# A change to a kernel

A Trainium2 kernel in Tile. Each change is traced through the code before it is run; then its result is given, and at the end why.

## The inputs

From the reference program:

~~~python
D_MODEL = 2048
BATCH = 1
SEQ = 256
DEPTH = 1
CHUNK = 64
N_META = 16
Q_BLOCK = 128
EPS = 1e-6
D_SSM = D_MODEL // 2
SSM_GROUP = 16
N_SSM_GROUPS = D_SSM // SSM_GROUP
SSM_STATE = 64
DT_MIN = 1e-3
DT_MAX = 1e-1
MLA_HEADS = 8
QK_NOPE = 128
QK_ROPE = 64
V_HEAD = 128
Q_LORA = 512
KV_LORA = 256
D_ATTN = MLA_HEADS * V_HEAD
ROPE_BASE = 10000.0
D_MIX = D_SSM + D_ATTN
D_IN = D_SSM + Q_LORA + KV_LORA + QK_ROPE
D_FF = 5504
CONV_W = 3
kernel_name = "hybrid_s5_mla_convffn_block"
_first_inputs = setup_inputs
_narrow_inputs = setup_inputs
~~~

The reference program's inputs, by name, type and shape:

~~~text
x: float32 [1, 256, 2048]
meta_tokens: float32 [16, 2048]
mix_norm: float32 [1, 2048]
w_in: float32 [1, 2048, 1856]
lam_re: float32 [1, 64, 64]
lam_im: float32 [1, 64, 64]
log_dt: float32 [1, 64]
b_re: float32 [1, 64, 64, 16]
b_im: float32 [1, 64, 64, 16]
c_re: float32 [1, 64, 16, 64]
c_im: float32 [1, 64, 16, 64]
d_skip: float32 [1, 1024]
w_glu: float32 [1, 1024, 1024]
b_glu: float32 [1, 1024]
q_a_norm: float32 [1, 512]
w_q_b: float32 [1, 512, 1536]
kv_a_norm: float32 [1, 256]
w_kv_b: float32 [1, 256, 2048]
out_norm_ssm: float32 [1, 1024]
out_norm_attn: float32 [1, 1024]
w_out: float32 [1, 2048, 2048]
ffn_norm: float32 [1, 2048]
w_up: float32 [1, 2048, 11008]
conv_w: float32 [1, 3, 5504]
conv_b: float32 [1, 5504]
w_down: float32 [1, 5504, 2048]
final_norm: float32 [2048]
~~~

## The kernel

This version passes the check below.

~~~python
import math
import numpy as np
import concourse.bass as bass
import concourse.tile as tile
from concourse import mybir
from concourse.masks import make_identity
F32 = mybir.dt.float32
F32R = mybir.dt.float32r
BF16 = mybir.dt.bfloat16
I32 = mybir.dt.int32
AF = mybir.ActivationFunctionType
ALU = mybir.AluOpType
AX = mybir.AxisListType
PSUM = bass.MemoryType.PSUM
P = 128
RAW_BUFS = 4
SPLIT_BUFS = 3
D = 2048
KT = D // P
SEQ = 256
META = 16
L = SEQ + META
T0 = META - 2
TG = L - T0
DS = 1024
ST = DS // P
QL = 512
KVL = 256
H = 8
NOPE = 128
ROPE = 64
VH = 128
FF = 5504
FT = FF // P
EPS = 1e-6
SCALE = 1.0 / math.sqrt(NOPE + ROPE)
NEG = -1.0e30
G = 64
C = 16
NQ = G // 2
Q = 4
NJ = L // Q
NT = G // 4
J0 = T0 // Q
NS = NJ - J0
TS = Q * NS
VEC = {}
_o = 0
for _n, _w in (("mix", 16), ("ffn", 16), ("fin", 16), ("qa", 4), ("kva", 2), ("ossm", 8),
               ("oattn", 8), ("bglu", 8), ("cw0", FT), ("cw1", FT), ("cw2", FT), ("cb", FT)):
    VEC[_n] = _o
    _o += _w
NV = _o
TWO_PI_A = 6.28125
TWO_PI_B = float((np.array([2 * math.pi - TWO_PI_A], np.float32).view(np.uint32) & np.uint32(0xFFFFF000)).view(np.float32)[0])
TWO_PI_C = float(np.float32(2 * math.pi - TWO_PI_A - TWO_PI_B))
MAGIC = 12582912.0
LN2_A = 0.693359375
LN2_B = math.log(2.0) - LN2_A
CB = 8
class Stream:
    def __init__(self, nc, pool, src):
        self.nc, self.pool, self.src = nc, pool, src
        self.total = src.shape[0]
        self.loaded, self.split, self.left, self.n = [], [], [], 0
        self.done, self.plain = 0, 29
    def load(self):
        n = self.n
        self.n += 1
        raw = self.pool.tile([P, CB, P], F32, name=f"raw{n}", tag="raw", bufs=RAW_BUFS)
        for i in range(2 if n == 0 else 1):
            part = slice(4 * i, 4 * i + 4) if n == 0 else slice(0, CB)
            dma = self.nc.sync.dma_start(out=raw[:, part].rearrange("p a b -> p (a b)"),
                                         in_=self.src[n][:, part.start * P:part.stop * P])
            self.last = dma.ins
        self.loaded.append(raw)
    def ahead(self, n):
        nc = self.nc
        while len(self.split) < n:
            if not self.loaded:
                if self.n == self.total:
                    return
                self.load()
            raw = self.loaded.pop(0)
            if len(self.split) + self.done < self.plain:
                self.split.append((raw, raw))
                continue
            wh = self.pool.tile([P, CB, P], F32R, name="wh", tag="wh", bufs=SPLIT_BUFS)
            wl = self.pool.tile([P, CB, P], F32R, name="wl", tag="wl", bufs=SPLIT_BUFS)
            nc.scalar.copy(out=wh, in_=raw)
            self.last_lo = nc.vector.tensor_tensor(out=wl, in0=raw, in1=wh.bitcast(F32), op=ALU.subtract).ins
            self.split.append((wh, wl))
    def chunk(self):
        self.ahead(1)
        self.done += 1
        return self.split.pop(0)
    def blocks(self, n):
        k = 0
        while k < n:
            if not self.left:
                wh, wl = self.chunk()
                self.left = [(wh[:, i], wl[:, i]) for i in range(CB)]
                self.ahead(self.look)
            m = min(len(self.left), n - k)
            part, self.left = self.left[:m], self.left[m:]
            yield k, part
            k += m
            self.tick((0.44 if self.done <= self.plain else 0.33) * m)
    def gemm_plain(self, ps, xs, start=True, stop=True):
        n = len(xs)
        for k, part in self.blocks(n):
            for i, (w, _) in enumerate(part):
                self.nc.tensor.matmul(ps, lhsT=w, rhs=xs[k + i], start=start and k + i == 0,
                                      stop=stop and k + i == n - 1)
    def gemm(self, ps, xs, start=True, stop=True):
        pe, n = self.nc.tensor, len(xs)
        for k, part in self.blocks(n):
            for i, (wh, wl) in enumerate(part):
                xh, xl = xs[k + i]
                pe.matmul(ps, lhsT=wh, rhs=xh, start=start and k + i == 0, stop=False)
                pe.matmul(ps, lhsT=wh, rhs=xl, start=False, stop=False)
            for i, (wh, wl) in enumerate(part):
                pe.matmul(ps, lhsT=wl, rhs=xs[k + i][0], start=False, stop=stop and k + i == n - 1)
    def gemm_half(self, ps, xs):
        for k, part in self.blocks(CB):
            for i, (w, _) in enumerate(part):
                for e in range(2):
                    self.nc.tensor.matmul(ps[64 * e:64 * e + 64], lhsT=w[:, 64 * e:64 * e + 64], rhs=xs[2 * (k + i) + e],
                                          start=k + i == 0, stop=k + i == CB - 1)
    def gemm_wide(self, ps, xs):
        pe, n = self.nc.tensor, len(xs)
        def heads(k, part):
            for i, (wh, wl) in enumerate(part):
                pe.matmul(ps, lhsT=wh, rhs=xs[k + i], start=k + i == 0, stop=k + i == n - 1)
        def tails(k, part):
            for i, (wh, wl) in enumerate(part):
                pe.matmul(ps[:, 0], lhsT=wl, rhs=xs[k + i][:, 0], start=False, stop=False)
        for k, part in self.blocks(n):
            for f in (heads, tails) if k == 0 else (tails, heads):
                f(k, part)
def body(tc, nc, A, out, dbg=None):
    from contextlib import ExitStack, nullcontext
    v, s, pe, gp = nc.vector, nc.scalar, nc.tensor, nc.gpsimd
    def dump(name, ap):
        if dbg and name in dbg:
            nc.sync.dma_start(out=dbg[name], in_=ap)
    with ExitStack() as top:
        const = top.enter_context(tc.tile_pool(name="const", bufs=1))
        wpool = top.enter_context(tc.tile_pool(name="wpool", bufs=1))
        pmm = top.enter_context(tc.tile_pool(name="pmm", bufs=1, space=PSUM))
        W = Stream(nc, wpool, A["w_stream"])
        def ps_mm(name):
            return pmm.tile([P, 512], F32, name=name, tag="mm", bufs=2)
        def ps_ax(name, tag="sc"):
            return pmm.tile([P, 512], F32, name=name, tag=tag, bufs=2)
        vec = const.tile([P, NV], F32, name="vec")
        hT = const.tile([P, KT, L], F32, name="hT")
        prm = const.tile([P, 3, NQ], F32, name="prm")
        BC = const.tile([P, 2, 2, NQ, C], F32, name="BC", tag="BC")
        Bp, Cp = BC[:, 0], BC[:, 1]
        dsk = const.tile([P, NT // 2, 2, C], F32, name="dsk")
        rot = const.tile([P, 2, L], F32, name="rot")
        def load(dst, src):
            nc.sync.dma_start(out=dst, in_=src)
        def load_h(k0, k1):
            load(hT[:, k0:k1, :], A["hT"][:, k0:k1, :])
        W.load()
        nc.scalar.dma_start(out=vec[:, 0:KT], in_=A["vecs"][:, 0:KT])
        load_h(0, 2)
        load_h(2, 4)
        W.load()
        load_h(4, 8)
        W.load()
        load(prm, A["ssm_lam"])
        W.load()
        load_h(8, 12)
        W.load()
        load_h(12, 16)
        W.load()
        def col(name, k):
            o = VEC[name] + k
            return vec[:, o:o + 1]
        ones = const.tile([P, P], F32, name="ones")
        v.memset(ones, 1.0)
        wm = ps_ax("warm")
        for _ in range(11):
            pe.matmul(wm[:, 0:P], lhsT=ones, rhs=ones, start=True, stop=True)
        ident = const.tile([P, P], F32, name="ident")
        make_identity(nc, ident)
        mq = const.tile([1, P], BF16, name="mq")
        gp.memset(mq, 0.0)
        gp.memset(mq[:, 0:64], 1.0)
        mneg = const.tile([1, 64], BF16, name="mneg")
        gp.memset(mneg, NEG)
        chains = []
        def tick(us):
            for c in list(chains):
                c[1] -= us
                while c[1] <= 0 and c in chains:
                    more = next(c[0], None)
                    if more is None:
                        chains.remove(c)
                    else:
                        c[1] += more
        def start(chain, us=0.0):
            chains.append([chain, us])
        def drain():
            while chains:
                tick(1.0)
        W.tick, W.look = tick, 0
        def rstd_cols(acc, n, width, nt, name, by_root=False):
            nb = width // nt
            ps = ps_ax(f"ps_{name}")
            for b in range(nb):
                pe.matmul(ps[0:nt, b:b + 1], lhsT=acc[:, b * nt:(b + 1) * nt], rhs=ones[:, 0:1],
                          start=True, stop=True)
            def tiny(i, dt=F32):
                return const.tile([P, 4], dt, name=f"{i}_{name}", tag=f"rs_{i}", bufs=2)[0:nt, 0:nb]
            m, y, z, y0 = tiny("m"), tiny("y"), tiny("z"), tiny("y0", I32)
            v.tensor_scalar(out=m, in0=ps[0:nt, 0:nb], scalar1=1.0 / n, scalar2=EPS, op0=ALU.mult, op1=ALU.add)
            if by_root:
                s.activation(out=z, in_=m, func=AF.Sqrt)
                v.reciprocal(out=y, in_=z)
                src = y
            else:
                v.tensor_scalar(out=y0, in0=m.bitcast(I32), scalar1=-0.5, scalar2=1597463007.0,
                                op0=ALU.mult, op1=ALU.add)
                src = y0.bitcast(F32)
            for _ in range(1 if by_root else 3):
                v.tensor_tensor(out=z, in0=src, in1=m, op=ALU.mult)
                v.scalar_tensor_tensor(out=z, in0=z, scalar=-0.5, in1=src, op0=ALU.mult, op1=ALU.mult)
                v.scalar_tensor_tensor(out=y, in0=z, scalar=1.5, in1=src, op0=ALU.add, op1=ALU.mult)
                src = y
            return y
        def rstd(acc, n, width, nt, name, got, wait=5.0, urgent=False):
            r = const.tile([P, L], F32, name=f"r_{name}", tag="rs_r", bufs=2)[:, :width]
            got.append(r)
            with tc.high_priority() if urgent else nullcontext():
                y = rstd_cols(acc, n, width, nt, name)
            yield wait
            with tc.high_priority() if urgent else nullcontext():
                ps = ps_ax(f"pb_{name}")
                for b in range(width // nt):
                    pe.matmul(ps[:, b * nt:(b + 1) * nt], lhsT=y[:, b:b + 1].to_broadcast([nt, P]),
                              rhs=ident[0:nt, 0:nt], start=True, stop=True)
                s.copy(out=r, in_=ps[:, :width])
        def preload(func, after):
            d = const.tile([1, 1], F32, name="tbl", tag="tbl")
            s.activation(out=d, in_=after, func=func)
        def square_add(acc, x, width, first, eng=v):
            sq = const.tile([P, L], F32, name="sq", tag="sq", bufs=2)[:, :width]
            s.activation(out=acc if first else sq, in_=x, func=AF.Square)
            if not first:
                eng.tensor_tensor(out=acc, in0=acc, in1=sq, op=ALU.add)
        MUL, ADD, SUB = ALU.mult, ALU.add, ALU.subtract
        def tt(o, a, b, op):
            v.tensor_tensor(out=o, in0=a, in1=b, op=op)
        mix = top.enter_context(ExitStack())
        s5x = ExitStack()
        s5 = s5x.enter_context(tc.tile_pool(name="s5", bufs=1))
        att = mix.enter_context(tc.tile_pool(name="att", bufs=1, side="right"))
        hgx = ExitStack()
        hgp = hgx.enter_context(tc.tile_pool(name="hg", bufs=1, side="right"))
        hg = hgp.tile([P, KT, L], F32, name="hg")
        u = s5.tile([P, ST, Q, NJ], F32, name="u", tag="u_nat")
        u4 = s5.tile([P, NT, 2, NJ], F32, name="u4", tag="u4")
        acc = const.tile([P, L], F32, name="ss_h", tag="ss", bufs=2)
        first = [ps_mm("pz0"), ps_mm("pz1"), ps_ax("pz2", "pt"), ps_ax("pz3", "pt")]
        for kq in range(4):
            ks = range(4 * kq, 4 * kq + 4)
            for k in ks:
                s.activation(out=hg[:, k], in_=hT[:, k], func=AF.Copy, scale=col("mix", k))
            for m in range(4):
                W.gemm_plain(first[m][:, :L], [hg[:, k] for k in ks], start=kq == 0, stop=kq == 3)
                square_add(acc, hT[:, 4 * kq + m], L, kq + m == 0, gp)
            if kq == 1:
                for t_, src in ((Bp, "ssm_b"), (Cp, "ssm_c")):
                    with tc.issue_after(W.last):
                        load(t_, A[src])
        got = []
        start(rstd(acc, D, L, 68, "h", got, 10.0, True), 4.0)
        def z_tile(m, ps):
            c0 = T0 if 8 <= m < 12 else 0
            (W.gemm_plain if m < 14 else W.gemm_half)(ps[:, :L - c0], [hg[:, k, c0:] for k in range(KT)])
            return ps
        first.append(z_tile(4, ps_ax("pz4", "py")))
        first.append(z_tile(5, ps_ax("pz5", "py")))
        load(vec[:, KT:], A["vecs"][:, KT:])
        load(dsk, A["ssm_d"])
        load(rot, A["rot"])
        drain()
        r0 = got[0]
        def small(name):
            return s5.tile([P, NQ], F32, name=name)
        def exp_exact(o, x, tag):
            xc, k, r, p = small(f"xc{tag}"), small(f"k{tag}"), small(f"rr{tag}"), small(f"pp{tag}")
            v.tensor_scalar(out=xc, in0=x, scalar1=-87.0, scalar2=89.0, op0=ALU.max, op1=ALU.min)
            v.tensor_scalar(out=k, in0=xc, scalar1=1.0 / math.log(2.0), scalar2=MAGIC, op0=MUL, op1=ADD)
            v.tensor_scalar(out=k, in0=k, scalar1=MAGIC, scalar2=None, op0=SUB)
            v.scalar_tensor_tensor(out=r, in0=k, scalar=-LN2_A, in1=xc, op0=MUL, op1=ADD)
            v.scalar_tensor_tensor(out=r, in0=k, scalar=-LN2_B, in1=r, op0=MUL, op1=ADD)
            v.tensor_scalar(out=p, in0=r, scalar1=1.0 / 5040.0, scalar2=None, op0=MUL)
            for f in (720.0, 120.0, 24.0, 6.0, 2.0, 1.0):
                v.scalar_tensor_tensor(out=p, in0=p, scalar=1.0 / f, in1=r, op0=ADD, op1=MUL)
            v.tensor_scalar(out=p, in0=p, scalar1=1.0, scalar2=None, op0=ADD)
            ki = s5.tile([P, NQ], I32, name=f"ki{tag}")
            v.tensor_scalar(out=ki, in0=k, scalar1=127.0, scalar2=8388608.0, op0=ADD, op1=MUL)
            tt(o, p, ki.bitcast(F32), MUL)
        lre, lim, ldt = prm[:, 0, :], prm[:, 1, :], prm[:, 2, :]
        dt_ = small("dt_")
        exp_exact(dt_, ldt, "d")
        mag, ar, ai = small("mag"), small("ar"), small("ai")
        tt(ar, lre, dt_, MUL)
        tt(ai, lim, dt_, MUL)
        n_, sn, cs = small("n_"), small("sn"), small("cs")
        v.tensor_scalar(out=n_, in0=ai, scalar1=1.0 / (2 * math.pi), scalar2=MAGIC, op0=MUL, op1=ADD)
        v.tensor_scalar(out=n_, in0=n_, scalar1=MAGIC, scalar2=None, op0=SUB)
        for c_ in (TWO_PI_A, TWO_PI_B, TWO_PI_C):
            v.scalar_tensor_tensor(out=ai, in0=n_, scalar=-c_, in1=ai, op0=MUL, op1=ADD)
        v.tensor_scalar(out=ai, in0=ai, scalar1=-3.1415925, scalar2=3.1415925, op0=ALU.max, op1=ALU.min)
        s.activation(out=sn, in_=ai, func=AF.Sin)
        s.activation(out=cs, in_=ai, func=AF.Sin, scale=0.5)
        preload(AF.Exp, cs[0:1, 0:1])
        exp_exact(mag, ar, "m")
        tt(cs, cs, cs, MUL)
        v.tensor_scalar(out=cs, in0=cs, scalar1=-2.0, scalar2=1.0, op0=MUL, op1=ADD)
        pw = s5.tile([P, 2, NQ, 5], F32, name="pw")
        gp.memset(pw[:, 0, :, 0:1], 1.0)
        gp.memset(pw[:, 1, :, 0:1], 0.0)
        a1r, a1i = small("a1r"), small("a1i")
        tt(a1r, mag, cs, MUL)
        tt(a1i, mag, sn, MUL)
        x1, x2 = small("x1"), small("x2")
        v.tensor_copy(out=pw[:, 0, :, 1], in_=a1r)
        v.tensor_copy(out=pw[:, 1, :, 1], in_=a1i)
        for k in (2, 3, 4):
            tt(x1, pw[:, 0, :, k - 1], a1r, MUL)
            tt(x2, pw[:, 1, :, k - 1], a1i, MUL)
            tt(pw[:, 0, :, k], x1, x2, SUB)
            tt(x1, pw[:, 0, :, k - 1], a1i, MUL)
            tt(x2, pw[:, 1, :, k - 1], a1r, MUL)
            tt(pw[:, 1, :, k], x1, x2, ADD)
        A4, A8, A16 = (s5.tile([P, 2, 2, NQ], F32, name=n) for n in ("A4", "A8", "A16"))
        gp.tensor_copy(out=A4[:, 0, 0], in_=pw[:, 0, :, 4])
        gp.tensor_copy(out=A4[:, 1, 0], in_=pw[:, 1, :, 4])
        pr_, pi_ = pw[:, 0, :, 4], pw[:, 1, :, 4]
        for a_ in (A8, A16):
            tt(x1, pr_, pr_, MUL)
            tt(x2, pi_, pi_, MUL)
            tt(a_[:, 0, 0], x1, x2, SUB)
            tt(x1, pr_, pi_, MUL)
            v.tensor_scalar(out=a_[:, 1, 0], in0=x1, scalar1=2.0, scalar2=None, op0=MUL)
            pr_, pi_ = a_[:, 0, 0], a_[:, 1, 0]
        for a_ in (A4, A8, A16):
            gp.tensor_copy(out=a_[:, 0, 1], in_=a_[:, 0, 0])
            gp.tensor_scalar(out=a_[:, 1, 1], in0=a_[:, 1, 0], scalar1=-1.0, scalar2=None, op0=MUL)
        den, cr, ci = small("den"), small("cr"), small("ci")
        tt(x1, lre, lre, MUL)
        tt(x2, lim, lim, MUL)
        tt(den, x1, x2, ADD)
        v.reciprocal(out=den, in_=den)
        nr = small("nr")
        v.tensor_scalar(out=nr, in0=a1r, scalar1=1.0, scalar2=None, op0=SUB)
        tt(x1, nr, lre, MUL)
        tt(x2, a1i, lim, MUL)
        tt(x1, x1, x2, ADD)
        tt(cr, x1, den, MUL)
        tt(x1, a1i, lre, MUL)
        tt(x2, nr, lim, MUL)
        tt(x1, x1, x2, SUB)
        tt(ci, x1, den, MUL)
        Bb = s5.tile([P, 2, NQ, C], F32, name="Bb")
        t1 = s5.tile([P, NQ, C], F32, name="t1", tag="U")
        crb = cr.unsqueeze(2).to_broadcast([P, NQ, C])
        cib = ci.unsqueeze(2).to_broadcast([P, NQ, C])
        tt(Bb[:, 0], Bp[:, 0], crb, MUL)
        tt(t1, Bp[:, 1], cib, MUL)
        tt(Bb[:, 0], Bb[:, 0], t1, SUB)
        tt(Bb[:, 1], Bp[:, 1], crb, MUL)
        tt(t1, Bp[:, 0], cib, MUL)
        tt(Bb[:, 1], Bb[:, 1], t1, ADD)
        v.tensor_scalar(out=Cp[:, 1], in0=Cp[:, 1], scalar1=-1.0, scalar2=None, op0=MUL)
        X = s5.tile([P, 2064], F32, name="X", tag="xl")[:, 0:2048].rearrange("p (b t r s i c) -> p b t r s i c",
                                                                          b=2, t=4, r=2, s=2, i=Q)
        lin = hgp.tile([P, 8, 2, 2, P], F32, name="lin")
        R = s5.tile([P, 2, NJ // 2, 2, 8], F32, name="R", tag="R")
        S = s5.tile([P, NJ, 2, NQ], F32, name="S", tag="S")
        Y = s5.tile([P, NQ, 2, Q, C], F32, name="Y", tag="Y")
        def products(a, bb, qs, n):
            ar_, ai_ = (x.unsqueeze(3).to_broadcast([P, 8, n, C]) for x in a)
            br_, bi_ = (bb[:, c_, qs].unsqueeze(2).to_broadcast([P, 8, n, C]) for c_ in range(2))
            T = s5.tile([P, 4, 8, n, C], F32, name="U", tag="U")
            T = [T[:, i] for i in range(4)]
            tt(T[0], br_, ar_, MUL)
            tt(T[1], bi_, ai_, MUL)
            tt(T[2], br_, ai_, MUL)
            tt(T[3], bi_, ar_, MUL)
            return T
        def ssm_y(b):
            qs = slice(8 * b, 8 * b + 8)
            T = products([pw[:, c_, qs, 0:Q] for c_ in range(2)], Cp, qs, Q)
            tt(Y[:, qs, 0], T[0], T[1], ADD)
            tt(Y[:, qs, 1], T[3], T[2], SUB)
        def ssm_spread():
            for x in range(8):
                t_lo, s2, g2 = x // 4, x // 2 % 2, x % 2
                for i in range(Q):
                    r = 64 * s2 + C * i
                    (nc.sync, nc.scalar)[i % 2].dma_start(out=u4[r:r + C, t_lo::2, g2, :], in_=u[C * x:C * x + C, :, i, :])
        def ssm_x(b):
            qs, X_ = slice(8 * b, 8 * b + 8), X[:, b % 2]
            T = products([pw[:, c_, qs, 4:0:-1] for c_ in range(2)], Bb, qs, 4)
            T = [t_.rearrange("p (t s) i c -> p t s (i c)", s=2) for t_ in T]
            Xv = X_.rearrange("p t r s i c -> p t r s (i c)")
            tt(Xv[:, :, 0], T[0], T[1], SUB)
            tt(Xv[:, :, 1], T[2], T[3], ADD)
            for e in range(2):
                pt = ps_ax(f"ptx{b}{e}", "pt")
                for t in range(2):
                    for c_ in range(2):
                        o_ = P * (2 * t + c_)
                        pe.transpose(pt[:, o_:o_ + P], X_[:, 2 * e + t, c_].rearrange("p s i c -> p (s i c)"), ident)
                s.copy(out=lin[:, 2 * b + e].rearrange("p t r n -> p (t r n)"), in_=pt)
        def ssm_in(b):
            ps = [ps_ax(f"psin{b}_{s2}", "py") for s2 in range(2)]
            for t in range(2):
                for c_ in range(2):
                    o_ = NJ * (2 * t + c_)
                    for s2 in range(2):
                        for g2 in range(2):
                            k_, n_ = slice(64 * s2, 64 * s2 + 64), slice(64 * g2, 64 * g2 + 64)
                            pe.matmul(ps[s2][n_, o_:o_ + NJ], lhsT=lin[k_, b, t, c_, n_], rhs=u4[k_, 2 * b + t, g2, :],
                                      start=True, stop=True)
            for s2 in range(2):
                s.copy(out=S[:, :, :, 4 * b + s2:4 * b + 4:2].rearrange("p j r t -> p t r j"),
                       in_=ps[s2][:, :4 * NJ].rearrange("p (t r j) -> p t r j", t=2, r=2))
        def ssm_pairs(b):
            qs = slice(4 * b, 4 * b + 8)
            for step, a_ in ((2, A4), (4, A8)):
                n = NJ // step
                to = S[:, step - 1::step, :, qs]
                for r in range(2):
                    tt(R[:, r, :n], S[:, step // 2 - 1::step, :, qs],
                       a_[:, r, :, qs].unsqueeze(1).to_broadcast([P, n, 2, 8]), MUL)
                tt(to, to, R[:, 0, :n], ADD)
                tt(to, to, R[:, 1, :n, ::-1], ADD)
        def ssm_scan():
            for j in range(7, NJ - 1, 4):
                pr_ = s5.tile([P, 2, 2, NQ], F32, name="pr_", tag="pr_", bufs=2)
                tt(pr_, S[:, j - 4].unsqueeze(1).to_broadcast([P, 2, 2, NQ]), A16, MUL)
                tt(S[:, j], S[:, j], pr_[:, 0], ADD)
                tt(S[:, j], S[:, j], pr_[:, 1, ::-1], ADD)
                yield 1.0
            F = s5.tile([P, 2, 8, 2, NQ], F32, name="F", tag="U")
            for lo, step, a_ in ((5, 4, A8), (2, 2, A4)):
                js = range(lo, NJ - 1, step)
                for j in js[::8]:
                    n = min(8, len(range(j, NJ - 1, step)))
                    hi = j + (n - 1) * step + 1
                    E, h_ = S[:, j:hi:step], step // 2
                    for r in range(2):
                        tt(F[:, r, :n], S[:, j - h_:hi - h_:step], a_[:, r].unsqueeze(1).to_broadcast([P, n, 2, NQ]), MUL)
                    tt(E, E, F[:, 0, :n], ADD)
                    tt(E, E, F[:, 1, :n, ::-1], ADD)
                    yield 3.0
        def rotate(dst, src, c0, w_):
            sw = att.tile([P, L], F32, name="sw", tag="sw", bufs=2)[:, :w_]
            for blk in range(4):
                a_, b_ = 32 * blk, 32 * (blk ^ 1)
                s.copy(out=sw[b_:b_ + 32], in_=src[a_:a_ + 32])
            tt(sw, sw, rot[:, 1, c0:c0 + w_], MUL)
            tt(dst, src, rot[:, 0, c0:c0 + w_], MUL)
            tt(dst, dst, sw, ADD)
        def norm_split(acc, src, n, width, feat, gname, hi, lo, tag, pace=0.0):
            got = []
            yield from rstd(acc, feat, width, {L: 68, TG: 86, TS: 65}[width], tag, got)
            r_ = got[0]
            for k in range(n):
                with tc.issue_after(W.last_lo) if pace else nullcontext():
                    v.scalar_tensor_tensor(out=src[:, k], in0=src[:, k], scalar=col(gname, k), in1=r_,
                                           op0=MUL, op1=MUL)
                if hi is not None:
                    s.copy(out=hi[:, k], in_=src[:, k])
                    tt(lo[:, k], src[:, k], hi[:, k].bitcast(F32), SUB)
                if pace:
                    yield pace
        def new_acc(tag, width):
            return const.tile([P, L], F32, name=f"ss_{tag}", tag="ss", bufs=2)[:, :width]
        def kernel_products(t):
            if t == 0:
                pk.extend(ps_ax(f"pk{g2}", "pt") for g2 in range(2))
            for s2 in range(2):
                q, r = 2 * t + s2, 32 * (2 * (t % 2) + s2)
                for c_ in range(2):
                    for g2 in range(2):
                        k_ = slice(64 * g2, 64 * g2 + 64)
                        pe.matmul(pk[g2][r:r + 32, 64 * (t // 2):64 * (t // 2) + 64],
                                  lhsT=Bb[k_, c_, 2 * t:2 * t + 2, :].rearrange("p s c -> p (s c)"),
                                  rhs=Y[k_, q, c_].rearrange("p k c -> p (k c)"), start=c_ == 0, stop=c_ == 1,
                                  tile_position=(64 * g2, r))
        def kernel_blocks():
            ks = s5.tile([P, NT // 2, 2, Q * C], F32, name="ks", tag="R")
            for g2 in range(2):
                src = pk[g2].rearrange("p (t k) -> p t k", k=Q * C)
                tt(ks[:, :, g2, 0:C], src[:, :, 0:C], dsk[:, :, g2], ADD)
                s.copy(out=ks[:, :, g2, C:], in_=src[:, :, C:])
            li.append(s5.tile([P, NT // 2, 2, P], F32, name="li0", tag="xl"))
            li.append(const.tile([P, NT // 2, 2, P], F32, name="li1", tag="BC"))
            for t_lo in range(2):
                gp.memset(li[t_lo], 0.0)
                for s2 in range(2):
                    r = 32 * (2 * t_lo + s2) + C * s2
                    for i in range(Q):
                        w_ = C * (Q - i)
                        o_ = 64 * s2 + C * i
                        load(li[t_lo][o_:o_ + C, :, :, o_:o_ + w_].rearrange("p t g n -> p (t g) n"),
                             ks[r:r + C, :, :, 0:w_].rearrange("p t g n -> p (t g) n"))
        pk, li = [], []
        W.look = SPLIT_BUFS - 1
        qa = att.tile([P, 4, TG], F32, name="qa", tag="qa")
        kva = att.tile([P, 2, L], F32, name="kva", tag="kva")
        kr = att.tile([P, L], F32, name="kr")
        qahl = att.tile([P, 2, 4, TG], F32R, name="qahl", tag="ybh")
        for m in range(15):
            c0 = T0 if 8 <= m < 12 else 0
            w_ = L - c0
            ps = first[m] if m < len(first) else z_tile(m, ps_mm(f"pz{m}"))
            dst = u[:, m] if m < 8 else qa[:, m - 8] if m < 12 else kva[:, m - 12] if m < 14 else kr
            if m < 8:
                tt(dst, ps[:, :L].rearrange("p (j i) -> p i j", i=Q), r0.rearrange("p (j i) -> p i j", i=Q), MUL)
            else:
                tt(dst, ps[:, :w_], r0[:, c0:], MUL)
            if m == 14:
                sw = att.tile([P, L], F32, name="sw", tag="sw", bufs=2)
                for e in range(2):
                    s.copy(out=sw[64 * e:64 * e + 64], in_=kr[64 - 64 * e:128 - 64 * e])
                tt(kr, kr, sw, ADD)
            if 8 <= m < 14:
                lo_ = 8 if m < 12 else 12
                if m == lo_:
                    acc = new_acc(f"z{m}", w_)
                square_add(acc, dst, w_, m == lo_)
            if m == 11:
                start(norm_split(acc, qa, 4, TG, QL, "qa", qahl[:, 0], qahl[:, 1], "qa"), 4.0)
            if m == 13:
                kvhl = att.tile([P, 2, 2, L], F32R, name="kvhl", tag="qa")
                kvh, kvl = kvhl[:, 0], kvhl[:, 1]
                start(norm_split(acc, kva, 2, L, KVL, "kva", kvh, kvl, "kva"), 4.0)
            if m == 5:
                ssm_x(0)
                ssm_x(1)
            if m == 6:
                ssm_x(2)
                ssm_x(3)
            if m in (7, 8):
                ssm_y(2 * (m - 7))
                ssm_y(2 * (m - 7) + 1)
            if m == 7:
                ssm_spread()
            for b in {9: (0, 1, 2), 10: (3, 4, 5), 11: (6, 7)}.get(m, ()):
                ssm_in(b)
                if b % 2:
                    ssm_pairs(b - 1)
            if m == 11:
                start(ssm_scan(), 0.0)
            if m >= 12:
                for t in range(6 * (m - 12), min(6 * (m - 12) + 6, NT)):
                    kernel_products(t)
        kernel_blocks()
        hgx.close()
        late = mix.enter_context(tc.tile_pool(name="late", bufs=1, side="right", reuse_waits="tile"))
        y4 = s5.tile([P, NT, 2, NJ], F32, name="y4", tag="u_nat")
        def ssm_out(b):
            py = [ps_ax(f"pyo{b}_{g2}", "pt") for g2 in range(2)]
            for g2 in range(2):
                for n in range(4):
                    t = 4 * b + n
                    pe.matmul(py[g2][:, n * NJ:(n + 1) * NJ], lhsT=li[t % 2][:, t // 2, g2, :], rhs=u4[:, t, g2, :],
                              start=n == 0, stop=False, skip_group_check=True)
            for n in range(4):
                for c_ in range(2):
                    for s2 in range(2):
                        q = 2 * (4 * b + n) + s2
                        for g2 in range(2):
                            k_ = slice(64 * g2, 64 * g2 + 64)
                            pe.matmul(py[g2][64 * s2:64 * s2 + 64, n * NJ + 1:(n + 1) * NJ],
                                      lhsT=Y[k_, q, c_].rearrange("p k c -> p (k c)"), rhs=S[k_, 0:NJ - 1, c_, q],
                                      start=False, stop=n == 3 and c_ == 1, skip_group_check=True)
            for g2 in range(2):
                s.activation(out=y4[:, 4 * b:4 * b + 4, g2, :],
                             in_=py[g2][:, :4 * NJ].rearrange("p (t j) -> p t j", t=4), func=AF.Gelu_apprx_tanh)
        def gather():
            for x in range(8):
                t_lo, s2, g2 = x // 4, x // 2 % 2, x % 2
                for i in range(Q):
                    r = 64 * s2 + C * i
                    (nc.sync, nc.scalar)[i % 2].dma_start(out=g[C * x:C * x + C, :, i, :], in_=y4[r:r + C, t_lo::2, g2, J0:])
        def gelu_split():
            for k in range(ST):
                s.copy(out=ghl[:, 0, k], in_=g[:, k].rearrange("p i j -> p (i j)"))
                tt(ghl[:, 1, k], g[:, k].rearrange("p i j -> p (i j)"), ghl[:, 0, k].bitcast(F32), SUB)
                yield 0.6
        krt = late.tile([P, L], F32, name="krt", tag="p_", bufs=2)
        rotate(krt, kr, 0, L)
        krr = att.tile([P, 2, L], F32, name="krr")
        gp.memset(krr, 0.0)
        for e in range(2):
            s.copy(out=krr[64 * e:64 * e + 64, e], in_=krt[64 * e:64 * e + 64])
        def ps_any(i):
            return ps_ax("pqkv", "py") if i // 2 % 2 else ps_mm("pqkv")
        qn = late.tile([P, H, TG], F32, name="qn", tag="n1")
        qr = att.tile([P, 4, TG], F32, name="qr")
        kn = late.tile([P, H, L], F32, name="kn", tag="n2")
        for m in range(12):
            ps = ps_any(m)
            W.gemm(ps[:, :TG], [(qahl[:, 0, k], qahl[:, 1, k]) for k in range(4)])
            if m < 8:
                s.copy(out=qn[:, m], in_=ps[:, :TG])
            else:
                rotate(qr[:, m - 8], ps[:, :TG], T0, TG)
            if m == 4:
                drain()
            if m >= 4 and m % 2 == 0:
                ssm_out(m // 2 - 2)
        g = s5.tile([P, ST, Q, NS], F32, name="g", tag="Y")
        gather()
        preload(AF.Exp, y4[0:1, NT - 1, 1, NJ - 1:NJ])
        ghl = s5.tile([P, 2, ST, TS], F32R, name="ghl", tag="S")
        start(gelu_split(), 16.0)
        for h in range(H):
            ps = ps_any(h)
            W.gemm(ps[:, :L], [(kvh[:, k], kvl[:, k]) for k in range(2)])
            s.copy(out=kn[:, h], in_=ps[:, :L])
        scm = ps_ax("scm")
        for h in range(H):
            o_ = scm[0:2, 16 * h:16 * h + 16]
            pe.matmul(o_, lhsT=qn[:, h, 0:2], rhs=kn[:, h, 0:META], start=True, stop=False)
            pe.matmul(o_, lhsT=qr[:, h // 2, 0:2], rhs=krr[:, h % 2, 0:META], start=False, stop=True)
        pm = late.tile([2, H, META], F32, name="pm")
        mx8 = late.tile([2, H], F32, name="mx8")
        scv = scm[0:2, 0:P].rearrange("p (h k) -> p h k", h=H)
        v.reduce_max(out=mx8, in_=scv, axis=AX.X)
        tt(pm, scv, mx8.unsqueeze(2).to_broadcast([2, H, META]), SUB)
        s.activation(out=pm, in_=pm, func=AF.Exp, scale=SCALE)
        v.reduce_sum(out=mx8, in_=pm, axis=AX.X)
        v.reciprocal(out=mx8, in_=mx8)
        wv = [[w_.rearrange("p n c -> p (n c)") for w_ in W.chunk()] for _ in range(2)]
        KB = ((0, 72), (72, 72), (144, 128))
        V = late.tile([P, 3, H * VH], F32, name="V", tag="V")
        for b, (t0, n) in enumerate(KB):
            for half in range(2):
                ps = ps_any(2 * b + half)
                cs_ = slice(512 * half, 512 * half + 512)
                for k in range(2):
                    xs = slice(t0, t0 + n)
                    pe.matmul(ps[:n], lhsT=kvh[:, k, xs], rhs=wv[k][0][:, cs_], start=k == 0, stop=False)
                    pe.matmul(ps[:n], lhsT=kvl[:, k, xs], rhs=wv[k][0][:, cs_], start=False, stop=False)
                    pe.matmul(ps[:n], lhsT=kvh[:, k, xs], rhs=wv[k][1][:, cs_], start=False, stop=k == 1)
                s.copy(out=V[:n, b, cs_], in_=ps[:n])
                tick(1.4)
        ybh = att.tile([P, H, TG], F32R, name="ybh", tag="ybh")
        ybl = s5.tile([P, H, TG], F32R, name="ybl", tag="xl")
        pmz = att.tile([2, H, P], F32, name="pmz", tag="qa")
        gp.memset(pmz, 0.0)
        tt(pmz[:, :, 0:META], pm, mx8.unsqueeze(2).to_broadcast([2, H, META]), MUL)
        BL = ((0, 144, 80, 2), (144, 272, 208, 130))
        prob, pTs, pys = {}, {}, {}
        def scores(h):
            sc = ps_ax(f"sc{h}")
            for c0, n, mk, q0 in BL:
                o_ = sc[:, c0:c0 + n]
                pe.matmul(o_, lhsT=qn[:, h, q0:q0 + P], rhs=kn[:, h, 0:n], start=True, stop=False)
                pe.matmul(o_, lhsT=qr[:, h // 2, q0:q0 + P], rhs=krr[:, h % 2, 0:n], start=False, stop=False)
                pe.matmul(sc[:, c0 + mk:c0 + n], lhsT=mq, rhs=mneg, start=False, stop=True)
            st = late.tile([P, 3, 2], F32, name="st", tag="st", bufs=3)
            p_ = late.tile([P, 416], F32, name="p_", tag="p_", bufs=2)
            for b, (c0, n, mk, q0) in enumerate(BL):
                v.reduce_max(out=st[:, 0, b:b + 1], in_=sc[:, c0:c0 + n], axis=AX.X)
            v.tensor_scalar(out=st[:, 1], in0=st[:, 0], scalar1=-SCALE, scalar2=None, op0=MUL)
            for b, (c0, n, mk, q0) in enumerate(BL):
                e_ = s.activation(out=p_[:, c0:c0 + n], in_=sc[:, c0:c0 + n], func=AF.Exp, scale=SCALE,
                                  bias=st[:, 1, b:b + 1], accum_out=st[:, 2, b:b + 1])
            v.reciprocal(out=st[:, 0], in_=st[:, 2])
            for b, (c0, n, mk, q0) in enumerate(BL):
                s.activation(out=p_[:, c0:c0 + n], in_=p_[:, c0:c0 + n], func=AF.Copy, scale=st[:, 0, b:b + 1])
            prob[h] = p_
            if h in (5, 7):
                with tc.issue_after(e_.ins):
                    W.ahead(h // 2 - 1)
        def turn(h):
            p_ = prob.pop(h)
            pt1, py = ps_ax(f"pt{h}", "pt"), ps_ax(f"py{h}", "py")
            for kb in range(2):
                for b in range(2):
                    pe.transpose(pt1[0:72, 256 * kb + P * b:256 * kb + P * b + P],
                                 p_[:, BL[b][0] + 72 * kb:BL[b][0] + 72 * kb + 72], ident)
            pe.transpose(py[:, 382:510], p_[:, 288:416], ident)
            pe.matmul(py[:, 510:512], lhsT=pmz[:, h, :], rhs=ident[0:2, 0:2], start=True, stop=True)
            pT = late.tile([P, 642], F32, name="pT", tag="pT", bufs=2)
            s.copy(out=pT[0:72, 130:642], in_=pt1[0:72])
            v.tensor_copy(out=pT[:, 0:130], in_=py[:, 382:512])
            pTs[h], pys[h] = pT, py
        def values(h):
            pT, py = pTs.pop(h), pys.pop(h)
            hs = slice(h * VH, (h + 1) * VH)
            pe.matmul(py[:, 0:TG], lhsT=V[0:72, 0, hs], rhs=pT[0:72, P:P + TG], start=True, stop=False)
            pe.matmul(py[:, 2:TG], lhsT=V[0:72, 1, hs], rhs=pT[0:72, P + TG:], start=False, stop=False)
            pe.matmul(py[:, P + 2:TG], lhsT=V[:, 2, hs], rhs=pT[:, 0:P], start=False, stop=True)
            square_add(yacc, py[:, 0:TG], TG, h == 0)
            s.activation(out=ybh[:, h], in_=py[:, 0:TG], func=AF.Copy, scale=col("oattn", h))
            v.scalar_tensor_tensor(out=ybl[:, h], in0=py[:, 0:TG], scalar=col("oattn", h),
                                   in1=ybh[:, h].bitcast(F32), op0=MUL, op1=SUB)
            if h == H - 1:
                preload(AF.Sigmoid, ybh[0:1, h, 0:1].bitcast(F32))
        yacc = new_acc("yb", TG)
        for h in range(H + 2):
            if h < H:
                scores(h)
            tick(1.4)
            if 1 <= h <= H:
                turn(h - 1)
            tick(1.4)
            if h >= 2:
                values(h - 2)
            tick(1.4)
        drain()
        got_y = []
        start(rstd(yacc, DS, TG, 86, "yb", got_y, 5.0, True), 2.0)
        def w_out(xh, xl, ds_, then=None):
            for d in ds_:
                ps = ps_mm("po")
                w_ = xh.shape[-1]
                W.gemm(ps[:, :w_], [(xh[:, k], xl[:, k]) for k in range(8)])
                if w_ == TG:
                    o_ = late.tile([P, TG], F32, name="o_", tag="pT", bufs=2)
                    tt(o_, ps[:, :TG], got_y[0], MUL)
                    tt(hT[:, d, T0:], hT[:, d, T0:], o_, ADD)
                else:
                    o_ = hT[:, d, Q * J0:].rearrange("p (j i) -> p i j", i=Q)
                    tt(o_, o_, ps[:, :TS].rearrange("p (i j) -> p i j", i=Q), ADD)
                if then:
                    then(d)
        ya = late.tile([P, ST, TS], F32, name="ya", tag="n1")
        acc = new_acc("ya", TS)
        for m in range(ST):
            ps = ps_mm("pg")
            W.gemm(ps[:, :TS], [(ghl[:, 0, k], ghl[:, 1, k]) for k in range(8)])
            sg = late.tile([P, TS], F32, name="sg", tag="p_", bufs=2)
            s.activation(out=sg, in_=ps[:, :TS], func=AF.Sigmoid, bias=col("bglu", m))
            tt(ya[:, m], g[:, m].rearrange("p i j -> p (i j)"), sg, MUL)
            if m == ST - 1:
                preload(AF.Silu, sg[0:1, 0:1])
            square_add(acc, ya[:, m], TS, m == 0)
        yah = late.tile([P, ST, TS], F32R, name="yah", tag="n2")
        yal = late.tile([P, ST, TS], F32R, name="yal", tag="V")
        start(norm_split(acc, ya, ST, TS, DS, "ossm", yah, yal, "ya", 1.2), 4.0)
        w_out(ybh, ybl, range(16))
        drain()
        s5x.close()
        upx = ExitStack()
        up = upx.enter_context(tc.tile_pool(name="up", bufs=1, reuse_waits="tile"))
        h2 = up.tile([P, KT, 2, TG], F32R, name="h2")
        h2h, h2l = h2[:, :, 0], h2[:, :, 1]
        acc = const.tile([P, L], F32, name="ss_f", tag="ss", bufs=2)[:, :TG]
        def split_h2(k):
            s.activation(out=h2h[:, k], in_=hT[:, k, T0:], func=AF.Copy, scale=col("ffn", k))
            v.scalar_tensor_tensor(out=h2l[:, k], in0=hT[:, k, T0:], scalar=col("ffn", k),
                                   in1=h2h[:, k].bitcast(F32), op0=MUL, op1=SUB)
            square_add(acc, hT[:, k, T0:], TG, k == 0)
        w_out(yah, yal, range(16), split_h2)
        mix.close()
        fp = top.enter_context(tc.tile_pool(name="ffn", bufs=1, side="right", reuse_waits="tile"))
        mm = fp.tile([P, FT, 2, SEQ], F32R, name="mm")
        got = []
        start(rstd(acc, D, TG, 86, "f", got), 3.0)
        for f in range(FT):
            psg = ps_ax("pu0", "pt")[:, :TG]
            W.gemm(psg, [(h2h[:, k], h2l[:, k]) for k in range(KT)])
            psv = ps_mm("pu1").rearrange("p (s t) -> p s t", s=2)
            W.gemm_wide(psv, [h2[:, k, :, 2:] for k in range(KT)])
            r2 = got[0]
            gt = up.tile([P, TG], F32, name="gt", tag="gt", bufs=2)
            tt(gt, psg, r2, MUL)
            cv = up.tile([P, SEQ], F32, name="cv", tag="cv", bufs=2)
            v.tensor_scalar(out=cv, in0=gt[:, 0:SEQ], scalar1=col("cw0", f), scalar2=col("cb", f),
                            op0=MUL, op1=ADD)
            for w_ in (1, 2):
                v.scalar_tensor_tensor(out=cv, in0=gt[:, w_:w_ + SEQ], scalar=col(f"cw{w_}", f), in1=cv,
                                       op0=MUL, op1=ADD)
            s.activation(out=cv, in_=cv, func=AF.Silu)
            vl = up.tile([P, SEQ], F32, name="vl", tag="vl", bufs=2)
            s.copy(out=vl, in_=psv[:, 1])
            tt(vl, psv[:, 0], vl, ADD)
            tt(vl, vl, r2[:, 2:], MUL)
            tt(vl, vl, cv, MUL)
            s.copy(out=mm[:, f, 0], in_=vl)
            tt(mm[:, f, 1], vl, mm[:, f, 0].bitcast(F32), SUB)
        upx.close()
        acc = const.tile([P, L], F32, name="ss_o", tag="ss", bufs=2)[:, :SEQ]
        for d in range(KT):
            ps = ps_mm("pd").rearrange("p (s t) -> p s t", s=2)
            h3 = hT[:, d, META:]
            if d < KT - 1:
                W.gemm_wide(ps, [mm[:, f] for f in range(FT)])
                tt(h3, h3, ps[:, 1], ADD)
            else:
                W.gemm(ps[:, 0], [(mm[:, f, 0], mm[:, f, 1]) for f in range(FT)])
            tt(h3, h3, ps[:, 0], ADD)
            square_add(acc, h3, SEQ, d == 0)
            if d == 0:
                preload(AF.Sqrt, acc[0:1, 0:1])
            v.tensor_scalar(out=h3, in0=h3, scalar1=col("fin", d), scalar2=None, op0=MUL)
        with tc.high_priority():
            r3 = rstd_cols(acc, D, SEQ, P, "o", True)
        with tc.tile_pool(name="res", bufs=1, reuse_waits="tile") as rp:
            for d4 in range(4):
                for tb in range(2):
                    pt = ps_ax(f"pf{d4}{tb}", ("pt", "py", "mm", "sc")[d4])
                    for d in range(4):
                        pe.transpose(pt[:, d * P:(d + 1) * P],
                                     hT[:, 4 * d4 + d, META + P * tb:META + P * tb + P], ident)
                    o = rp.tile([P, 512], F32, name="o", tag=f"o{d4}{tb}")
                    if tb:
                        s.activation(out=o, in_=pt, func=AF.Copy, scale=r3[:, tb:tb + 1])
                    else:
                        v.tensor_scalar(out=o, in0=pt, scalar1=r3[:, tb:tb + 1], scalar2=None, op0=MUL)
                    nc.sync.dma_start(out=out[P * tb:P * tb + P, 512 * d4:512 * d4 + 512], in_=o)
def layout(x, meta_tokens, mix_norm, w_in, lam_re, lam_im, log_dt, b_re, b_im, c_re, c_im, d_skip, w_glu, b_glu,
           q_a_norm, w_q_b, kv_a_norm, w_kv_b, out_norm_ssm, out_norm_attn, w_out, ffn_norm, w_up, conv_w, conv_b,
           w_down, final_norm):
    f = np.ascontiguousarray
    A = {}
    h = np.concatenate([meta_tokens, x[0]], axis=0)
    A["hT"] = f(h.T.reshape(KT, P, L).transpose(1, 0, 2))
    def blocks(w, cols):
        w = w[:, cols]
        k, m = w.shape
        return w.reshape(k // P, P, m // P, P).transpose(2, 0, 1, 3).reshape(-1, P, P)
    ar = np.arange
    wz = blocks(w_in[0], ar(0, 1792)).reshape(14, 2, 8, P, P)
    parts = [wz[:4].reshape(4, 4, 4, P, P).transpose(1, 0, 2, 3, 4).reshape(64, P, P), wz[4:].reshape(-1, P, P)]
    wk = w_in[0][:, 1792:].reshape(KT // 2, 2, P, 64)
    parts.append(wk.transpose(0, 2, 1, 3).reshape(KT // 2, P, P))
    hd = ar(H)[:, None]
    qn = (hd * 192 + ar(128)[None]).ravel()
    qr = (hd * 192 + 128 + ar(64)[None]).ravel()
    parts.append(blocks(w_q_b[0], np.concatenate([qn, qr])))
    parts.append(blocks(w_kv_b[0], (hd * 256 + ar(128)[None]).ravel()))
    wv = w_kv_b[0][:, (hd * 256 + 128 + ar(128)[None]).ravel()]
    parts.append(wv.reshape(2, P, 8, P).transpose(0, 2, 1, 3).reshape(16, P, P))
    wa = blocks(w_out[0][DS:], ar(D))
    parts += [blocks(w_glu[0], ar(DS)), wa]
    parts.append(blocks(w_out[0][:DS], ar(D)))
    parts.append(blocks(w_up[0], (ar(FT)[:, None, None] * P + ar(2)[None, :, None] * FF
                                  + ar(P)[None, None, :]).ravel()))
    parts.append(blocks(w_down[0], ar(D)))
    ws = np.concatenate(parts, axis=0)
    n = ws.shape[0] // CB
    A["w_stream"] = f(ws.reshape(n, CB, P, P).transpose(0, 2, 1, 3).reshape(n, P, CB * P))
    def vc(a):
        return a.reshape(-1, P).T
    cw = conv_w[0]
    A["vecs"] = f(np.concatenate([vc(mix_norm[0]), vc(ffn_norm[0]), vc(final_norm), vc(q_a_norm[0]),
                                  vc(kv_a_norm[0]), vc(out_norm_ssm[0]), vc(out_norm_attn[0]), vc(b_glu[0]),
                                  vc(cw[0]), vc(cw[1]), vc(cw[2]), vc(conv_b[0])], axis=1))
    def st(a):
        a = a.reshape((NQ, 2, 64) + a.shape[2:])
        return a.transpose((1, 2, 0) + tuple(range(3, a.ndim))).reshape((P, NQ) + a.shape[3:])
    A["ssm_lam"] = f(np.stack([st(lam_re[0]), st(lam_im[0]), st(np.repeat(log_dt[0][:, None], 64, axis=1))], axis=1))
    A["ssm_b"] = f(np.stack([st(b_re[0]), st(b_im[0])], axis=1))
    A["ssm_c"] = f(np.stack([st(c_re[0].transpose(0, 2, 1)), st(c_im[0].transpose(0, 2, 1))], axis=1))
    d = d_skip[0].reshape(NT // 2, 2, 2, 2, C)
    dm = np.zeros((2, 2, 2, C, NT // 2, 2, C), np.float32)
    for c in range(C):
        for s2 in range(2):
            dm[:, s2, s2, c, :, :, c] = d[:, :, s2, :, c].transpose(1, 0, 2)
    A["ssm_d"] = f(dm.reshape(P, NT // 2, 2, C))
    pos = np.arange(L, dtype=np.float32)
    inv = (1.0 / (np.float32(10000.0) ** (np.arange(0, ROPE, 2, dtype=np.float32) / np.float32(ROPE)))).astype(np.float32)
    ang = (inv[:, None] * pos[None, :]).astype(np.float64)
    cos, sin = np.cos(ang).astype(np.float32), np.sin(ang).astype(np.float32)
    A["rot"] = f(np.stack([np.concatenate([cos] * 4), np.concatenate([-sin, sin, -sin, sin])], axis=1))
    return A
def kernel(**inputs):
    import concourse.bacc as bacc
    from concourse.bass_utils import run_bass_kernel_spmd
    arrays = layout(**{k: np.asarray(a) for k, a in inputs.items()})
    nc = bacc.Bacc("TRN2", target_bir_lowering=False, num_devices=1, dynamic_dma_scratch_size=1024)
    aps = {k: nc.dram_tensor(f"in_{k}", a.shape, mybir.dt.from_np(a.dtype), kind="ExternalInput").ap()
           for k, a in arrays.items()}
    o = nc.dram_tensor("out_dram", (SEQ, D), F32, kind="ExternalOutput").ap()
    with tile.TileContext(nc, schedule_with_timeline_sim=True) as tc:
        body(tc, nc, aps, o)
    r = run_bass_kernel_spmd(nc, [{f"in_{k}": a for k, a in arrays.items()}], core_ids=[0])
    res = r.results[0]["out_dram"]
    return np.ascontiguousarray(res.reshape(1, SEQ, D))
~~~

## The check

Each version is built for the chip and then run in the instruction-level simulator with its race detector on. The run must end, and the outputs must be finite and agree with the reference within bounds. A version can fail by a data race, a semaphore race, a deadlock, NaN or inf, wrong values, a read of memory that it has not written, or a refusal by the build. The simulator fills memory that was never written with NaN and refuses most reads of bytes that still belong to an earlier tile. Tile gives a tile its slot at its first write; tiles of one tag take their slots in the order in which the code first writes them, while other ready work may be reordered; a deadlock over slots is found when the kernel is built.

## Change 1, to the kernel above

~~~diff
--- before.py
+++ after.py
@@ -450,7 +450,7 @@
                 tt(pr_, S[:, j - 4].unsqueeze(1).to_broadcast([P, 2, 2, NQ]), A16, MUL)
                 tt(S[:, j], S[:, j], pr_[:, 0], ADD)
                 tt(S[:, j], S[:, j], pr_[:, 1, ::-1], ADD)
-                yield 1.0
+                yield 0.8
             F = s5.tile([P, 2, 8, 2, NQ], F32, name="F", tag="U")
             for lo, step, a_ in ((5, 4, A8), (2, 2, A4)):
                 js = range(lo, NJ - 1, step)
@@ -462,7 +462,7 @@
                         tt(F[:, r, :n], S[:, j - h_:hi - h_:step], a_[:, r].unsqueeze(1).to_broadcast([P, n, 2, NQ]), MUL)
                     tt(E, E, F[:, 0, :n], ADD)
                     tt(E, E, F[:, 1, :n, ::-1], ADD)
-                    yield 3.0
+                    yield 2.0
         def rotate(dst, src, c0, w_):
             sw = att.tile([P, L], F32, name="sw", tag="sw", bufs=2)[:, :w_]
             for blk in range(4):
@@ -618,15 +618,6 @@
                 s.copy(out=qn[:, m], in_=ps[:, :TG])
             else:
                 rotate(qr[:, m - 8], ps[:, :TG], T0, TG)
-            if m == 4:
-                drain()
-            if m >= 4 and m % 2 == 0:
-                ssm_out(m // 2 - 2)
-        g = s5.tile([P, ST, Q, NS], F32, name="g", tag="Y")
-        gather()
-        preload(AF.Exp, y4[0:1, NT - 1, 1, NJ - 1:NJ])
-        ghl = s5.tile([P, 2, ST, TS], F32R, name="ghl", tag="S")
-        start(gelu_split(), 16.0)
         for h in range(H):
             ps = ps_any(h)
             W.gemm(ps[:, :L], [(kvh[:, k], kvl[:, k]) for k in range(2)])
@@ -723,23 +714,29 @@
             if h >= 2:
                 values(h - 2)
             tick(1.4)
-        drain()
+            if h == 2:
+                drain()
+            if 2 <= h < 6:
+                ssm_out(h - 2)
+            if h == 5:
+                g = s5.tile([P, ST, Q, NS], F32, name="g", tag="Y")
+                gather()
+                ghl = s5.tile([P, 2, ST, TS], F32R, name="ghl", tag="S")
+                start(gelu_split(), 18.0)
         got_y = []
         start(rstd(yacc, DS, TG, 86, "yb", got_y, 5.0, True), 2.0)
-        def w_out(xh, xl, ds_, then=None):
-            for d in ds_:
-                ps = ps_mm("po")
-                w_ = xh.shape[-1]
-                W.gemm(ps[:, :w_], [(xh[:, k], xl[:, k]) for k in range(8)])
-                if w_ == TG:
-                    o_ = late.tile([P, TG], F32, name="o_", tag="pT", bufs=2)
-                    tt(o_, ps[:, :TG], got_y[0], MUL)
-                    tt(hT[:, d, T0:], hT[:, d, T0:], o_, ADD)
-                else:
-                    o_ = hT[:, d, Q * J0:].rearrange("p (j i) -> p i j", i=Q)
-                    tt(o_, o_, ps[:, :TS].rearrange("p (i j) -> p i j", i=Q), ADD)
-                if then:
-                    then(d)
+        def project(xh, xl, ps):
+            w_ = xh.shape[-1]
+            W.gemm(ps[:, :w_], [(xh[:, k], xl[:, k]) for k in range(8)])
+            return ps
+        def add_attn(d, ps):
+            o_ = late.tile([P, TG], F32, name="o_", tag="pT", bufs=2)
+            tt(o_, ps[:, :TG], got_y[0], MUL)
+            tt(hT[:, d, T0:], hT[:, d, T0:], o_, ADD)
+        ahead = [project(ybh, ybl, ps_ax("po", t_)) for t_ in ("py", "py", "pt")]
+        drain()
+        for d, ps in enumerate(ahead):
+            add_attn(d, ps)
         ya = late.tile([P, ST, TS], F32, name="ya", tag="n1")
         acc = new_acc("ya", TS)
         for m in range(ST):
@@ -754,7 +751,8 @@
         yah = late.tile([P, ST, TS], F32R, name="yah", tag="n2")
         yal = late.tile([P, ST, TS], F32R, name="yal", tag="V")
         start(norm_split(acc, ya, ST, TS, DS, "ossm", yah, yal, "ya", 1.2), 4.0)
-        w_out(ybh, ybl, range(16))
+        for d in range(len(ahead), KT):
+            add_attn(d, project(ybh, ybl, ps_mm("po")))
         drain()
         s5x.close()
         upx = ExitStack()
@@ -767,7 +765,11 @@
             v.scalar_tensor_tensor(out=h2l[:, k], in0=hT[:, k, T0:], scalar=col("ffn", k),
                                    in1=h2h[:, k].bitcast(F32), op0=MUL, op1=SUB)
             square_add(acc, hT[:, k, T0:], TG, k == 0)
-        w_out(yah, yal, range(16), split_h2)
+        for d in range(KT):
+            ps = project(yah, yal, ps_mm("po"))
+            o_ = hT[:, d, Q * J0:].rearrange("p (j i) -> p i j", i=Q)
+            tt(o_, o_, ps[:, :TS].rearrange("p (i j) -> p i j", i=Q), ADD)
+            split_h2(d)
         mix.close()
         fp = top.enter_context(tc.tile_pool(name="ffn", bufs=1, side="right", reuse_waits="tile"))
         mm = fp.tile([P, FT, 2, SEQ], F32R, name="mm")
@@ -849,7 +851,7 @@
     wv = w_kv_b[0][:, (hd * 256 + 128 + ar(128)[None]).ravel()]
     parts.append(wv.reshape(2, P, 8, P).transpose(0, 2, 1, 3).reshape(16, P, P))
     wa = blocks(w_out[0][DS:], ar(D))
-    parts += [blocks(w_glu[0], ar(DS)), wa]
+    parts += [wa[:24], blocks(w_glu[0], ar(DS)), wa[24:]]
     parts.append(blocks(w_out[0][:DS], ar(D)))
     parts.append(blocks(w_up[0], (ar(FT)[:, None, None] * P + ar(2)[None, :, None] * FF
                                   + ar(P)[None, None, :]).ravel()))
~~~

### Trace

1. The diff, hunk by hunk.
 - `ssm_scan`: the yields go from 1.0 to 0.8 and from 3.0 to 2.0. This affects chain pacing over `S`, `F` (tag "U") and `pr_`.
 - q loop: `drain()`, the four `ssm_out` calls, `g` (tag "Y"), `gather()`, `preload(AF.Exp...)`, `ghl` (tag "S") and the start of `gelu_split` are removed.
 - Attention loop: at the end of each trip, `drain()` at h == 2, `ssm_out(h - 2)` for h = 2..5, and `g`, `gather`, `ghl`, `start(gelu_split(), 18.0)` at h == 5. `ssm_out` takes two PSUM tiles of tag "pt" and reads `li[0]` (s5 tag "xl"), `li[1]` (const tag "BC"), `u4`, `Y`, `S`; it writes `y4` (tag "u_nat").
 - `w_out` is split into `project` and `add_attn`. Three projections go ahead into "py", "py", "pt", with a `drain()` before their adds.
 - The remaining attention loop starts at d = 3; the SSM half of the projection is written inline.
 - `layout`: `wa[:24]` comes before `w_glu`, then `wa[24:]`.

2. Weight order. `blocks(w_out[0][DS:], ar(D))` has 16 × 8 = 128 blocks, eight per output tile. Three early projections use 24 blocks, glu uses 64, then d = 3..15 uses 104. `wa[:24]`, glu, `wa[24:]` matches that exactly, and every piece is a multiple of CB = 8, so chunk boundaries stay aligned. Closed.

3. With the drain at m == 4 gone, is `kvhl` written in the code before the k-projection reads it? The kva chain starts at 4.0 after m = 13. `gemm_half` ticks 0.44 × 8 = 3.52, leaving 0.48. The q loop ticks 0.33 × 4 = 1.32 per trip. At m = 0 the counter is -0.84, so the statistics run and 5.0 is added: 4.16. Then m = 1, 2, 3 give 2.84, 1.52, 0.20, and m = 4 gives -1.12, where the split runs to its end (pace 0, no yields). The loop over `kvh` comes after m = 11. Closed.

4. The same for `qahl`. It starts at 4.0 after m = 11. Tile 12 ticks 3.52 twice: 0.48, then -3.04, which plus 5.0 is 1.96. The first half of tile 13 gives -1.56 and it finishes. `ssm_scan` has 15 yields of 0.8 and 2 + 5 yields of 2.0, 26 in all. Tiles 12 to 14 tick 17.6 and the q loop 15.84, so it ends in the q loop; `drain()` at h == 2 stands before `ssm_out(0)` anyway. Closed.

5. Tags of the moved tiles. `g` takes "Y" at h == 5, after `ssm_out(3)`, the last reader of `Y`. `ghl` takes "S" after the same call. `y4` takes the slot of `u`, whose last reader is `ssm_spread`. These three close by code order.

6. `li[0]` is `s5.tile(..., name="li0", tag="xl")`, in a pool with bufs=1. The other later tile of that tag is `ybl = s5.tile([P, H, TG], F32R, name="ybl", tag="xl")`. Who comes first now? `ybl` is first written by `v.scalar_tensor_tensor(out=ybl[:, h], ...)` in `values(0)`, at h == 2. `ssm_out(0)` stands after `values(0)` in the same trip, and `ssm_out(3)` ends trip 5. All four read `lhsT=li[t % 2][:, t // 2, g2, :]` with even t = 4b and 4b + 2, hence `li[0]`. Before the change those readers all preceded `ybl`. Now the single slot frees only after `ssm_out(3)`, while `ybl` needs it from trip 2.

7. Can the scheduler let the `ybl` write wait and run the four `ssm_out` calls first? This depends on what the stalled write holds. It reads `py[:, 0:TG]`, so `py0` cannot be released; `values(1)` holds `py1` likewise. Tag "py" has bufs=2. At trip 3, `turn(2)` writes `py2` through `pe.transpose(py[:, 382:510], p_[:, 288:416], ident)`; it has no slot.

8. What follows on tag "pt" (bufs=2)? The order of first writes there is pt0, pt1, the two of `ssm_out(0)`, pt2, two of `ssm_out(1)`, pt3, two of `ssm_out(2)`, pt4, two of `ssm_out(3)`.
 - `ssm_out(0)`: pt0 and pt1 are copied to pT0 and pT1, so both slots free. It can run.
 - pt2: its transposes read `p_` of head 2, and its copy needs the slot of pT0, free once the matmuls of `values(0)` are done. Those write `py0`, already held. `ssm_out(1)` can run.
 - pt3: likewise, using the slot of pT1. `ssm_out(2)` can run.
 - pt4: it needs `p_` of head 4. `p_` has bufs=2, and head 2's tile is still to be read by the transpose into `py2`, which has no slot. Head 3's tile is held too, since its transpose writes `py3`, which is first written after `py2`; head 4's `p_` is therefore never written, and neither is pt4.

9. Could `ssm_out(3)` overtake pt4? Tiles of one tag are first written in the order of the code, so it may not. Supposing pt4 were written, its copy would need pT4, whose slot waits on `values(2)`, which waits on `py2`; pt4 would hold one of two slots. As pt4 is never written, `ssm_out(3)` cannot finish.

10. The cycle is closed: the `ybl` write waits for `li0`'s release; the release waits for `ssm_out(3)`; that waits for pt4; pt4 waits for head 4's `p_`; that waits for the transpose into `py2`; `py2` waits for `py0`; `py0` waits for the `ybl` write. No timing choice is in it, since every link is a slot or data dependence or the order of first writes within a tag.

11. Could it be a stale read instead, `ybl` overwriting `li0`? That needs the slot handed over with readers of `li0` outstanding. A slot goes over after all accessors of its former tile, and the reads of `li0` are recorded accessors of it. So the write waits and nothing is corrupted.

12. Remaining places, briefly. `li1` sits in "BC", with no later tile of that tag. The early projections use one bank each, 258 of 512 columns. `got_y[0]` is filled before the first `add_attn`. `gelu_split` is completed before the glu `W.gemm`. Dropping the Exp preload only moves a table load: the Trainium skill's ScalarE page says a compiler pass puts a load before each activation that needs one. All closed.

13. Weighing: weight order, chain pacing and the reuse of "Y", "S" and "u_nat" hold. The one fault is the reuse of "xl", where `ybl` is first written three trips before `li0` is last read. With two "py" slots and two `p_` slots the stall reaches the "pt" order before `ssm_out(3)`. The forecast is a slot deadlock found when the kernel is built.

Verdict before the run: it deadlocks (chance of passing: 3 in 100).

### Result

The version deadlocked.

~~~text
DeadlockException: Deadlock detected!
Tile raw43_2377 (needed by I-2378, InstDMACopy from kernel.py::73) is waiting for a slot of tag 'raw' of pool 'wpool' (bufs=4); all of that tag's slots are held by raw39_2070, raw40_2226, raw41_2281, raw42_2338.
Tile ybl_1764 (needed by I-1848, InstTensorScalarPtr from kernel.py::702) is waiting for a slot of tag 'xl' of pool 's5' (bufs=1); all of that tag's slots are held by li0_1292.
Tile py2_1911 (needed by I-1916, InstMatmult from kernel.py::688) is waiting for a slot of tag 'py' of pool 'pmm' (bufs=2); all of that tag's slots are held by py0_1804, py1_1832.
Tile p__1981 (needed by I-1985, InstActivation from kernel.py::672) is waiting for a slot of tag 'p_' (without tag= or offset=, a tile's tag is its name) of pool 'late' (bufs=2); all of that tag's slots are held by p__1822, p__1901.
Tile sc6_2173 (needed by I-2174, InstMatmult from kernel.py::663) is waiting for a slot of tag 'sc' of pool 'pmm' (bufs=2); all of that tag's slots are held by sc4_1973, sc5_2053.
If the tiles on a line above must be live at the same time, raise bufs= for their tag or give some of them another tag.
  line 894, in kernel: with tile.TileContext(nc, schedule_with_timeline_sim=True) as tc:
~~~

## Trying a fix

Steps 6 to 10 already found this fault: `ybl_1764` waits for the one "xl" slot, held by `li0_1292`; `py2_1911` and `p__1981` are the stalls of steps 7 and 8. `ybl` needs a slot free before trip 2: "U", whose last user, `ssm_scan`, ends in the q loop.

~~~diff
--- before.py
+++ after.py
@@ -381,5 +381,5 @@
         tt(Bb[:, 1], Bb[:, 1], t1, ADD)
         v.tensor_scalar(out=Cp[:, 1], in0=Cp[:, 1], scalar1=-1.0, scalar2=None, op0=MUL)
-        X = s5.tile([P, 2064], F32, name="X", tag="xl")[:, 0:2048].rearrange("p (b t r s i c) -> p b t r s i c",
+        X = s5.tile([P, 2048], F32, name="X", tag="xl")[:, 0:2048].rearrange("p (b t r s i c) -> p b t r s i c",
                                                                           b=2, t=4, r=2, s=2, i=Q)
         lin = hgp.tile([P, 8, 2, 2, P], F32, name="lin")
@@ -651,5 +651,5 @@
                 tick(1.4)
         ybh = att.tile([P, H, TG], F32R, name="ybh", tag="ybh")
-        ybl = s5.tile([P, H, TG], F32R, name="ybl", tag="xl")
+        ybl = s5.tile([P, H, TG], F32R, name="ybl", tag="U")
         pmz = att.tile([2, H, P], F32, name="pmz", tag="qa")
         gp.memset(pmz, 0.0)
~~~

`F`, the last earlier tile of "U", needs 26 of the 33.44 that the z and q loops tick after its chain starts, so its accesses precede `ybl` in the code and none needs attention. `ybl` raises "U" from 2048 to 2064 words, while `X` lowers "xl" from 2064 to 2048, keeping the pool's total. The interleaved "pt" tiles then drain in order. A second stall hidden by the first remains the main risk, and a modest one. Chance of passing: 88 in 100.

The patched version passed the check.

The run confirms that "U" is free for `ybl` and that the pool still fits; the patched version was not run on a chip. The patch cures the fault for the check and gives up none of change 1. Its safety rests on the pacing of `ssm_scan`, since `drain()` at h == 2 stands after `values(0)`; calling it before that would remove this reliance. No run tested the `X` hunk alone.

## Why change 1 failed

The deciding rule is the stated slot rule: a tag with bufs=1 hands its slot over only after every use of the former tile, and tiles of one tag are first written in code order. Before the change every `ssm_out` call stood ahead of the first write of `ybl`, which protected the shared "xl" slot.

On a chip. The build stops while the instructions are being ordered, so no program exists and nothing reaches a chip.

The trace in hindsight. The forecast before the run of change 1 was right. Steps 6 and 7 decided it, and steps 8 to 10 closed the cycle. The message confirms the `ybl`, `py2` and head 4 `p_` waits; the "pt" link rests on the code alone. Recounts agree: 26 for the scan against 17.6 + 15.84 ticks, and -1.12 for the kva chain at m = 4. The failed build leaves step 12's checks untested, but the patched version keeps those lines and passes. Step 11's doubt about a stale read is settled: the write waited.

To carry over. When calls that read a tile move later in the code, list every tile sharing its tag and find each one's first write. A first write that now precedes the last moved reader, and finds every slot of its tag held, deadlocks if no other slot of the tag can come free and that reader waits in turn, directly or through other slots, the order of first writes or data, for the stalled write. With bufs=1 one held tile is enough.
